# A change to a kernel

A Trainium2 kernel in Tile. Each change is traced through the code before it is run; then its result is given, and at the end why.

## The inputs

From the reference program:

~~~python
D_MODEL = 1024
BATCH = 1
SEQ = 512
DEPTH = 2
HG_HEADS = 4
HG_DIM = 64
HG_WIDTH = HG_HEADS * HG_DIM
HG_CHUNK = 64
ATT_HEADS = 4
ATT_DIM = 64
ATT_WIDTH = ATT_HEADS * ATT_DIM
IDX_HEADS = 8
IDX_DIM = 64
TOPK_MAX = 256
Q_BLOCK = 128
ROPE_THETA = 10000.0
SSM_HEADS = 8
SSM_HEADDIM = 64
SSM_WIDTH = SSM_HEADS * SSM_HEADDIM
SSM_GROUPS = 2
SSM_STATE = 128
SSM_CONV = 4
SSM_CHUNK = 128
CONV_CH = SSM_WIDTH + 2 * SSM_GROUPS * SSM_STATE
MIX_WIDTH = HG_WIDTH + ATT_WIDTH + SSM_WIDTH
IN_SPLITS = (HG_WIDTH, HG_WIDTH, HG_WIDTH, HG_WIDTH,
             ATT_WIDTH, ATT_DIM, ATT_DIM, IDX_HEADS * IDX_DIM, IDX_DIM, IDX_HEADS,
             SSM_WIDTH, CONV_CH, SSM_HEADS)
IN_WIDTH = (4 * HG_WIDTH + ATT_WIDTH + 2 * ATT_DIM + IDX_HEADS * IDX_DIM + IDX_DIM + IDX_HEADS
            + SSM_WIDTH + CONV_CH + SSM_HEADS)
D_FF = 2816
EPS = 1e-6
NEG_BIG = -1e30
kernel_name = "hybrid_hgrn2_dsa_ssd_macaron_adaln"
_drawn_inputs = setup_inputs
def setup_inputs(seed: int = 0) -> dict:
    key = jax.random.key(seed)
    ks = jax.random.split(key, 24)
    f32 = jnp.float32
    def nrm(k, shape, s):
        return jax.random.normal(k, shape, f32) * s
    x = nrm(ks[0], (BATCH, SEQ, D_MODEL), 1.0)
    c = nrm(ks[1], (BATCH, D_MODEL), 1.0)
    w_ada = nrm(ks[2], (DEPTH, D_MODEL, 9 * D_MODEL), 0.5 * D_MODEL ** -0.5)
    b_ada = nrm(ks[3], (DEPTH, 9 * D_MODEL), 0.02)
    norm_g = 1.0 + nrm(ks[4], (DEPTH, 3, D_MODEL), 0.05)
    w_ffn_gu = nrm(ks[5], (DEPTH, 2, D_MODEL, 2 * D_FF), D_MODEL ** -0.5)
    w_ffn_down = nrm(ks[6], (DEPTH, 2, D_FF, D_MODEL), D_FF ** -0.5)
    w_in = nrm(ks[7], (DEPTH, D_MODEL, IN_WIDTH), D_MODEL ** -0.5)
    w_out = nrm(ks[8], (DEPTH, MIX_WIDTH, D_MODEL), MIX_WIDTH ** -0.5)
    lb_logits = nrm(ks[9], (DEPTH, HG_WIDTH), 1.0)
    hg_norm_g = 1.0 + nrm(ks[10], (DEPTH, HG_WIDTH), 0.05)
    idx_k_norm_g = 1.0 + nrm(ks[11], (DEPTH, IDX_DIM), 0.05)
    idx_k_norm_b = nrm(ks[12], (DEPTH, IDX_DIM), 0.01)
    conv_w = nrm(ks[13], (DEPTH, SSM_CONV, CONV_CH), SSM_CONV ** -0.5)
    conv_b = nrm(ks[14], (DEPTH, CONV_CH), 0.01)
    dt0 = jnp.exp(jax.random.uniform(ks[15], (DEPTH, SSM_HEADS), f32, math.log(1e-3), math.log(1e-1)))
    dt_bias = dt0 + jnp.log(-jnp.expm1(-dt0))
    a_log = jnp.log(jax.random.uniform(ks[16], (DEPTH, SSM_HEADS), f32, 1.0, 16.0))
    d_skip = 1.0 + nrm(ks[17], (DEPTH, SSM_HEADS), 0.1)
    ssm_norm_g = 1.0 + nrm(ks[18], (DEPTH, SSM_WIDTH), 0.05)
    final_norm_g = 1.0 + nrm(ks[19], (D_MODEL,), 0.05)
    return {"x": x, "c": c, "w_ada": w_ada, "b_ada": b_ada, "norm_g": norm_g,
            "w_ffn_gu": w_ffn_gu, "w_ffn_down": w_ffn_down, "w_in": w_in, "w_out": w_out,
            "lb_logits": lb_logits, "hg_norm_g": hg_norm_g, "idx_k_norm_g": idx_k_norm_g,
            "idx_k_norm_b": idx_k_norm_b, "conv_w": conv_w, "conv_b": conv_b, "dt_bias": dt_bias,
            "a_log": a_log, "d_skip": d_skip, "ssm_norm_g": ssm_norm_g, "final_norm_g": final_norm_g}
def setup_inputs(seed=0):
    import zlib
    import numpy as np
    out = dict(_drawn_inputs(seed))
    spreads = {}
    factors = {'hg_norm_g': 7.421,
     'idx_k_norm_g': 8.0,
     'idx_k_norm_b': 8.0,
     'conv_b': 8.0,
     'd_skip': 3.173,
     'ssm_norm_g': 3.647}
    for name, (base, spread) in spreads.items():
        noise = np.random.default_rng([zlib.crc32(name.encode()), seed]).standard_normal(out[name].shape)
        drawn = base * np.exp(spread * noise) if base else spread * noise
        out[name] = __import__('jax').numpy.asarray(drawn.astype(out[name].dtype))
    for name, factor in factors.items():
        out[name] = (out[name] * factor).astype(out[name].dtype)
    return out
~~~

## The kernel

This version passes the check below. Parts that the changes do not touch are left out, as marked.

~~~python
import math
from contextlib import ExitStack
import numpy as np
import concourse.bacc as bacc
import concourse.bass as bass
import concourse.tile as tile
from concourse import mybir
from concourse.bass_utils import run_bass_kernel_spmd
F32 = mybir.dt.float32
F32R = mybir.dt.float32r
U8 = mybir.dt.uint8
AF = mybir.ActivationFunctionType
OP = mybir.AluOpType
AX = mybir.AxisListType
P = 128
D = 1024
S = 512
NF = D // P
NB = S // P
DEPTH = 2
DFF = 2816
NJ = DFF // P
EPS = 1e-6
NEG = -1e30
GONE = -3e38
TOPK = 128
IH = 8
AH = 4
SH = 8
WAHEAD = 3000
SEQ = "xwxwxwxxxxx"
WE = (1, 0, 0, 1)
KR = (3, 4)
NA = 8
SPACE = 1.0
LEVLAT = 11.0
ATTLAT = 9.0
IDXLAT = 3.6
HP = 500
ORD = 'thas'
DORD = 'hiqvc'
HOLD = 2.5
FP = (2,)
KT = (7, 10)
KO = (2, 3, 4, 5, 6, 7)
SLOTS = {"H": 16, "A": 14, "B": 19, "C": 18}
WBUF = 3
GF = (6, 7, 10, 11, 12, 13, 14, 15, 16, 17)
NU = 18
DSPLIT = ((0, 6), (6, 11))
LEVELS = (64, 32, 16, 8, 4, 2, 1)
C_UP, C_LOW, C_NEG, C_COSF, C_SINF, C_COST, C_SINT, C_END = 0, 128, 256, 384, 896, 1408, 1536, 1664
V_BADA, V_NG, V_HGG, V_SSG, V_CW, V_CB, V_DS, V_END = 0, 72, 96, 98, 102, 134, 142, 146
R_KG, R_KB, R_DTB, R_ALOG, R_END = 0, 64, 128, 136, 144
def body(nc, tc, A):
    ctx = ExitStack()
    with ctx:
        pool = lambda name, bufs, **kw: ctx.enter_context(tc.tile_pool(name=name, bufs=bufs, **kw))
        cp = pool("consts", 1)
        wp = pool("weights", 4)
        ap = pool("acts", 1)
        sp = pool("small", 2)
        pm = pool("psmm", 2, space=bass.MemoryType.PSUM)
        pq = pool("pssm", 2, space=bass.MemoryType.PSUM)
        V, ACT, PE, GP = nc.vector, nc.scalar, nc.tensor, nc.gpsimd
        def act(tag, name, dt=F32, shape=(P, S)):
            return ap.tile(list(shape), dt, name=name, tag="act" + tag, bufs=SLOTS[tag])
        def mm(name, shape=(P, S)):
            return pm.tile(list(shape), F32, name=name, tag="mm")
        def sm(name, shape=(P, S)):
            return pq.tile(list(shape), F32, name=name, tag="sm", bufs=2)
        def pair(name):
            return pq.tile([P, 2, S], F32, name=name, tag="pair", bufs=2)
        def blk(b):
            return slice(b * P, (b + 1) * P)
        with tc.high_priority(0):
            ident = cp.tile([P, P], F32, name="ident")
            nc.sync.dma_start(ident, A["ident"])
            cT = cp.tile([P, NF], F32, name="cT")
            nc.sync.dma_start(cT, A["cT"])
            vec = [cp.tile([P, V_END], F32, name=f"vec{l}") for l in range(DEPTH)]
            nc.sync.dma_start(vec[0], A["vecs"][0])
            X = []
            for f in range(NF):
                t = cp.tile([P, S], F32, name=f"x{f}")
                nc.sync.dma_start(t, A["xT"][:, f, :])
                X.append(t)
        cst = cp.tile([P, C_END], F32, name="cst")
# ... lines 89 to 95 left out
        fng = cp.tile([P, NF], F32, name="fng")
        masks = cp.tile([P, len(LEVELS), NB * 64], U8, name="masks")
        lbl = cp.tile([P, DEPTH, 2], F32, name="lbl")
        rows = [cp.tile([P, R_END], F32, name=f"rows{l}") for l in range(DEPTH)]
        def late_constants():
            nc.sync.dma_start(cst, A["cst"])
            nc.sync.dma_start(vec[1], A["vecs"][1])
            nc.sync.dma_start(fng, A["fng"])
            nc.sync.dma_start(lbl, A["lbl"])
            for l in range(DEPTH):
                nc.sync.dma_start(rows[l], A["rows"][l])
        ones = cp.tile([P, P], F32, name="ones")
        V.memset(ones, 1.0)
        mhalf = cp.tile([P, 16], F32, name="mhalf")
        V.memset(mhalf, -0.5)
        cond = cp.tile([P, NF], F32, name="cond")
        with tc.high_priority(0):
            ACT.activation(cond, cT, AF.Silu)
            crow = cp.tile([P, 2, S], F32, name="crow")
            for h in range(2):
                ps = mm("crowp")
                for k in range(4):
                    PE.transpose(ps[:, blk(k)], cond[:, 4 * h + k:4 * h + k + 1].to_broadcast([P, P]), ident)
                ACT.activation(crow[:, h], ps, AF.Copy)
        lbs = cp.tile([P, DEPTH, 2, 2], F32, name="lbs")
        def lower_bounds():
            w = cp.tile([P, 4, 2], F32, name="lbw")
            e0, e1, t0 = w[:, 0], w[:, 1], w[:, 2]
            V.tensor_tensor(t0, lbl[:, 0], lbl[:, 1], op=OP.max)
            V.tensor_tensor(e0, lbl[:, 0], t0, op=OP.subtract)
            V.tensor_tensor(e1, lbl[:, 1], t0, op=OP.subtract)
            ACT.activation(w[:, 0:2], w[:, 0:2], AF.Exp)
            V.tensor_add(t0, e0, e1)
            V.reciprocal(t0, t0)
            V.tensor_mul(e0, e0, t0)
            V.tensor_mul(e1, e1, t0)
            V.tensor_sub(lbs[:, 0, 0], e0, e0)
            V.tensor_add(t0, e0, e1)
            V.tensor_sub(lbs[:, 1, 0], t0, e0)
            for l in range(DEPTH):
                V.tensor_scalar(lbs[:, l, 1], lbs[:, l, 0], -1.0, 1.0, op0=OP.mult, op1=OP.add)
        mod = [cp.tile([P, NU, 4], F32, name=f"mod{l}") for l in range(DEPTH)]
        gsc = [cp.tile([P, 3, NF], F32, name=f"gsc{l}") for l in range(DEPTH)]
        gate_of = lambda l, i, f: mod[l][:, i * 6 + 4 + f // 4, f % 4:f % 4 + 1]
        shift_of = lambda l, i, f: mod[l][:, i * 6 + f // 2, 2 * (f % 2) + 1:2 * (f % 2) + 2]
        def ada(l, u, first=False):
            part = sp.tile([P, 4, 2], F32, name="adap", bufs=3)
            for q in range(8):
                c, h = divmod(q, 2)
                raw = act("C", "adaw")
                dma = nc.sync.dma_start(raw, A["wada"][l, u, q]).ins
                if first:
                    floor[1] = dma
                V.scalar_tensor_tensor(raw, raw, 1.0, crow[:, h], op0=OP.mult, op1=OP.mult,
                                       accum_out=part[:, c, h:h + 1])
                if first and q % 4 == 3:
                    ada_fin(l, u, part, (c - 1, c + 1))
                    yield
            if not first:
                ada_fin(l, u, part, (0, 4))
        def ada_fin(l, u, part, cs):
# ... lines 157 to 168 left out
        def ada_side(items):
            for it in items:
                if it:
                    for _ in ada(*it):
                        pass
                yield
        HS = S // 2
        half = lambda th: slice(th * HS, (th + 1) * HS)
        ssq_t = {}
        def sumsq(f, h=slice(0, S), tag="C", eng=GP):
            sq = act(tag, "sq")
            ACT.activation(sq[:, h], X[f][:, h], AF.Square)
            if f == 0:
                ssq_t["t"] = sq
            else:
                (eng if f < NF - 1 else V).tensor_add(ssq_t["t"][:, h], ssq_t["t"][:, h], sq[:, h])
        def update(f, ps, gate, nxt, done, h=slice(0, S)):
            V.scalar_tensor_tensor(X[f][:, h], ps[:, h], gate, X[f][:, h], op0=OP.mult, op1=OP.add)
            if done:
                sumsq(f, h)
            if nxt:
                xsplit(*nxt, f)
        def scaled_x(f, h):
            ACT.activation(X[f][:, h], X[f][:, h], AF.Copy, scale=fng[:, f:f + 1])
        def finish(h, prb):
            rb = act("C", "rb", shape=(P, HS))
            ACT.activation(rb, prb, AF.Copy)
            for f in range(0, NF, 2):
                t = act("C", "fin", shape=(P, 2, HS))
                V.tensor_mul(t[:, 0], X[f][:, h], prb)
                if f in FP:
                    GP.tensor_mul(t[:, 1], X[f + 1][:, h], rb)
                else:
                    V.tensor_mul(t[:, 1], X[f + 1][:, h], prb)
                (nc.sync, nc.scalar)[f // 2 % 2].dma_start(A["out"][:, f:f + 2, h], t)
        def rstd(bs, tag):
            n = len(bs)
            ps = tag("msps", (P, n))
            for i, b in enumerate(bs):
                PE.matmul(ps[:, i:i + 1], ssq_t["t"][:, blk(b)], ones[:, 0:1], start=True, stop=True)
            rs = sp.tile([P, n], F32, name="rs")
            ssq_t["mean"] = V.tensor_scalar(rs, ps, 1.0 / D, EPS, op0=OP.mult, op1=OP.add).ins
            GP.tensor_tensor(rs, rs, mhalf[:, :n], op=OP.pow)
            return rs
        def spread_rows(rs, tag):
            n = rs.shape[-1]
            rb = tag("rsb", (P, n * P))
            for i in range(n):
                PE.transpose(rb[:, blk(i)], rs[:, i:i + 1].to_broadcast([P, P]), ident)
            return rb
        def first_tiles():
            hh = [act("H", "hhi", F32R) for f in range(NF)]
            hl = [act("H", "hlo", F32R) for f in range(NF)]
            return hh, hl
        ahead = []
        def xsplit(l, i, f):
            hi, lo = act("H", "xhi", F32R), act("H", "xlo", F32R)
            g = gsc[l][:, i, f:f + 1]
            ACT.activation(hi, X[f], AF.Copy, scale=g)
            V.scalar_tensor_tensor(lo, X[f], g, hi.bitcast(F32), op0=OP.mult, op1=OP.subtract)
            ahead.append((hi, lo))
        def lead(l, i, ws, ps):
            ts = []
            with tc.high_priority(WAHEAD):
                for wh, wl, raw in ws:
                    r4 = raw.rearrange("p (a b m) -> p a b m", a=4, b=2)
                    GP.tensor_tensor(r4, r4,
                                     mod[l][:, i * 6:i * 6 + 4, 1::2][:, :, :, None].to_broadcast([P, 4, 2, P]),
                                     op=OP.mult)
                    r = act("A", "shw", shape=(P, P))
                    V.tensor_reduce(r, raw.rearrange("p (q m) -> p m q", q=NF), axis=AX.X, op=OP.add)
                    ts.append(r)
            pb = sm("pb", (P, 2))
            with tc.manual_schedule(engines={mybir.EngineType.PE}):
                for k, (xh, xl) in enumerate(ahead):
                    if k == KR[0]:
                        rs = rstd(range(NB), sm)
                    if k == KR[1]:
                        rb = act("C", "rb")
                        ACT.activation(rb, spread_rows(rs, sm), AF.Copy)
                    for (wh, wl, _), p in zip(ws, ps):
                        mm3(p, wh[:, blk(k)], wl[:, blk(k)], xh, xl, k == 0, k == NF - 1)
# ... lines 251 to 253 left out
            sb = sp.tile([P, 2], F32, name="sb")
            V.tensor_copy(sb, pb)
            hh, hl, tt = [], [], []
            with tc.manual_schedule(engines={mybir.EngineType.DVE}):
                for f in range(NF + 1):
                    if f < NF:
                        hi, t = act("H", "hhi", F32R), act("C", "ht")
                        V.scalar_tensor_tensor(t, X[f], gsc[l][:, i, f:f + 1], rb, op0=OP.mult, op1=OP.mult)
                        ACT.activation(hi, t, AF.Identity, bias=shift_of(l, i, f))
                        hh.append(hi)
                        tt.append(t)
                    if f:
# ... lines 266 to 268 left out
                        hl.append(lo)
            return hh, hl, sb, rb
        def weights(src, n, keep=False, eng=None):
            with tc.high_priority(max(0, min(WAHEAD, tc.cur_priority - floor[0]))):
                raw = wp.tile([P, n], F32, name="wraw", tag="wraw")
                nc.sync.dma_start(raw, src)
                hi = wp.tile([P, n], F32R, name="whi", tag="whi", bufs=WBUF)
                lo = wp.tile([P, n], F32R, name="wlo", tag="wlo", bufs=WBUF)
                ACT.activation(hi, raw, AF.Copy)
                (eng or V).tensor_sub(lo, raw, hi.bitcast(F32))
            return (hi, lo, raw) if keep else (hi, lo)
        clk = [0.0]
        def tick(us):
            clk[0] += us
        def weave(dense, chains):
            when = lambda e: e[0]() if callable(e[0]) else e[0]
            src, todo = [0.0, dense], [[0.0, g] for g in chains]
            while src or todo:
# ... lines 287 to 297 left out
                else:
                    todo.remove(e)
        def mm3(ps, wh, wl, xh, xl, first, last):
            tick(0.681)
            PE.matmul(ps, wh, xh, start=first, stop=False)
            PE.matmul(ps, wh, xl, start=False, stop=False)
            PE.matmul(ps, wl, xh, start=False, stop=last)
        floor = [0, None]
        def begin(pre):
            with tc.high_priority(0):
# ... lines 308 to 313 left out
                W = {}
                def product(k, j):
                    b = blk(k % 4)
                    for (wh, wl), ps in zip(W[j], pre[j]):
                        mm3(ps, wh[k // 4][:, b], wl[k // 4][:, b], hh[k], hl[k], k == 0, k == NF - 1)
                units = [ada(0, u, True) for u in range(4)]
                k = 0
                for step in SEQ:
                    if step == "x":
                        next(units[k // 2], None)
                        t = act("B", "ht")
                        GP.tensor_mul(t, X[k], rb)
                        g = dict(scale=gsc[0][:, 0, k:k + 1], bias=shift_of(0, 0, k))
                        ACT.activation(hh[k], t, AF.Identity, **g)
# ... lines 328 to 344 left out
        def first_weights(src, eng, big):
            raw = wp.tile([P, 1024], F32, name="wraw", tag="wraw")
            nc.sync.dma_start(raw, src)
            hi, lo = [], []
            if big:
                h = wp.tile([P, 1024], F32R, name="whi", tag="whi", bufs=WBUF)
                t = wp.tile([P, 1024], F32R, name="wlo", tag="wlo", bufs=WBUF)
# ... lines 352 to 354 left out
            for q in range(2):
                c = slice(q * 512, (q + 1) * 512)
                ACT.activation(hi[q], raw[:, c], AF.Copy)
                (V if eng else GP).tensor_sub(lo[q], raw[:, c], hi[q].bitcast(F32))
            return hi, lo
        def ffn(l, w, side, nxt):
            i = 2 * w
            n = NJ // 2
            pre = {}
            if l == 0 and i == 0:
                hh, hl = begin(pre)
            else:
                pre[0] = mm("pg"), sm("pu")
                hh, hl, sb, rb = lead(l, i, [weights(A["wgu"][l, w, 0, g], 1024, True) for g in range(2)], pre[0])
            for hf in range(2):
                ah, al = [], []
                for jj in range(n):
# ... lines 372 to 381 left out
                    a = act("C", "a")
                    if j == 0 and (l or i):
                        u = act("C", "u")
                        V.tensor_mul(a, pg, rb)
                        V.tensor_mul(u, pu, rb)
                        ACT.activation(a, a, AF.Silu, bias=sb[:, 0:1])
                        V.scalar_tensor_tensor(a, u, sb[:, 1:2], a, op0=OP.add, op1=OP.mult)
# ... lines 389 to 395 left out
                    al.append(lo)
                    if l == 0 and i == 0 and j == 0:
                        with tc.issue_after(floor[1]):
                            late_constants()
                    next(side, None)
                for f in range(NF):
                    pd = mm("pd")
                    ws = [weights(A["wdn"][l, w, hf, f, :, j0 * P:j1 * P], (j1 - j0) * P) for j0, j1 in DSPLIT]
                    def down(h, j0, j1):
                        for j in range(j0, j1):
                            g = j >= DSPLIT[1][0]
                            wh, wl = ws[g]
                            c = blk(j - DSPLIT[g][0])
                            mm3(pd[:, h], wh[:, c], wl[:, c], ah[j][:, h], al[j][:, h], j == 0, j == n - 1)
                    gate = gate_of(l, i, f)
                    if hf == 0 or nxt or f < NF - 1:
                        down(slice(0, S), 0, n)
                        update(f, pd, gate, nxt if hf else None, hf)
                        if hf and nxt is None:
                            scaled_x(f, slice(0, S))
                    else:
# ... lines 417 to 433 left out
        def bc(t, n, m):
            return t[:, :, None].to_broadcast([P, n, m])
        def bc(t, n, m):
            return t[:, :, None].to_broadcast([P, n, m])
        def mixer(l, nxt):
            iqp = pair("pq")
            iqp = [iqp[:, c] for c in range(2)]
            hh, hl, sb, rb = lead(l, 1, [weights(A["winF"][l, 2 + c], 1024, True) for c in range(2)], iqp)
            with tc.manual_schedule(engines={mybir.EngineType.PE}):
                mixer_woven(l, nxt, iqp, hh, hl, sb, rb)
        def mixer_woven(l, nxt, iqp, hh, hl, sb, rb):
            vc, rw = vec[l], rows[l]
# ... lines 446 to 448 left out
            b3 = lambda t: t.rearrange("p (b t) -> p b t", b=NB)
            def mark(k, lat):
                at[k] = clk[0] + lat
            def need(*ks):
                return lambda: max(at.get(k, math.inf) for k in ks)
            def need_pair(t=0.0):
                return lambda: max(t, min(pfree))
            def hold_pair(lat):
                pfree[pfree.index(min(pfree))] = clk[0] + lat
            def fm(c):
                wh, wl = weights(A["winF"][l, c], 1024, eng=GP if c in GF else None)
                ps = mm("pf")
                for k in range(NF):
                    mm3(ps, wh[:, blk(k)], wl[:, blk(k)], hh[k], hl[k], k == 0, k == NF - 1)
                    yield
                return ps
            def tm_group(name, n, kc, evac):
                ws = [weights(A[name][l, q], kc * n) for q in range(NF // kc)]
                for bp in range(2):
                    pp = mm("pt", (P, 2, n))
                    for kk in range(NF):
# ... lines 470 to 472 left out
                        for u in range(2):
                            b = 2 * bp + u
                            o = pp[:, u]
                            first = kk == 0 and u == 0
                            last = kk == NF - 1 and u == 1
                            g = dict(skip_group_check=True)
                            PE.matmul(o, hh[kk][:, blk(b)], wh[:, wk], start=first, stop=False, **g)
                            PE.matmul(o, hl[kk][:, blk(b)], wh[:, wk], start=False, stop=False, **g)
                            PE.matmul(o, hh[kk][:, blk(b)], wl[:, wk], start=False, stop=last, **g)
                        tick(0.72)
                        yield
                    evac(bp, pp)
            def rope_fm(ps, c=None, tag="A"):
                raw = act(tag, "rraw")
                if c is None:
                    ACT.activation(raw, ps, AF.Copy)
                else:
                    V.tensor_mul(raw, ps, rb)
                    ACT.activation(raw, raw, AF.Identity, bias=sb[:, c:c + 1])
                o = act(tag, "rope")
                for q in range(4):
                    d = q ^ 1
                    nc.scalar.dma_start(o[32 * q:32 * q + 32], raw[32 * d:32 * d + 32])
                V.tensor_tensor(o, o, sinF, op=OP.mult)
                GP.tensor_tensor(raw, raw, cosF, op=OP.mult)
                V.tensor_add(o, o, raw)
                return o
            kv = sp.tile([P, NB, 208], F32, name="kv", bufs=1)
            ak, av, ik, iw, dtr = (kv[:, :, c0:c1] for c0, c1 in ((0, 64), (64, 128), (128, 192), (192, 200), (200, 208)))
            iqr, aqr, kr_ = [], [], []
            def keys():
                V.tensor_scalar(iw, iw, IH ** -0.5 * 64 ** -0.5, None, op0=OP.mult)
                mean = sp.tile([P, NB], F32, name="lnm")
# ... lines 506 to 510 left out
                var = sp.tile([P, NB], F32, name="lnv")
                V.tensor_reduce(var, lsq, axis=AX.X, op=OP.add)
                V.tensor_scalar(var, var, 1.0 / 64, EPS, op0=OP.mult, op1=OP.add)
                GP.tensor_tensor(var, var, mhalf[:, :NB], op=OP.pow)
                V.tensor_tensor(ik, ik, bc(var, NB, 64), op=OP.mult)
                V.tensor_tensor(ik, ik, rw[:, None, R_KG:R_KG + 64].to_broadcast([P, NB, 64]), op=OP.mult)
                V.tensor_tensor(ik, ik, rw[:, None, R_KB:R_KB + 64].to_broadcast([P, NB, 64]), op=OP.add)
                t1 = sp.tile([P, NB, 32], F32, name="rt1")
# ... lines 519 to 523 left out
                    V.tensor_tensor(o1, x1, cosT, op=OP.mult)
                    V.tensor_tensor(o1, o1, t1, op=OP.subtract)
                    V.tensor_tensor(t1, x1, sinT, op=OP.mult)
                    V.tensor_tensor(o2, x2, cosT, op=OP.mult)
                    V.tensor_tensor(o2, o2, t1, op=OP.add)
                    ACT.activation(kr[:, :, 1], kr[:, :, 0], AF.Copy)
                    kr_.append(kr)
            xbc, sg, sz, vv = [], [], [], []
            kf, lf, hq = [], [], []
            def ropes():
                if not iqr:
                    iqr.extend(rope_fm(iqp[c], c) for c in range(2))
            def d_forget():
                for f in range(2):
                    ps = yield from fm(6 + f)
                    ropes()
                    k_, l_ = act("B", "kf"), act("B", "lf")
                    ACT.activation(l_, ps, AF.Sigmoid)
                    ACT.activation(k_, ps, AF.Sigmoid, scale=-1.0)
                    ub = lbs[:, l, 1, f:f + 1]
                    V.tensor_scalar(l_, l_, ub, lbs[:, l, 0, f:f + 1], op0=OP.mult, op1=OP.add)
                    V.tensor_scalar(l_, l_, 1e-30, None, op0=OP.max)
                    ACT.activation(k_, k_, AF.Copy, scale=ub)
                    kf.append(k_)
                    lf.append(l_)
                for f in range(2):
                    ACT.activation(lf[f], lf[f], AF.Ln)
                mark("hf", 4.0)
                for f in range(2):
                    t = act("B", "hq")
                    ACT.activation(t, (yield from fm(8 + f)), AF.Copy)
                    hq.append(t)
                mark("hq", 2.0)
            def d_index():
                def evac(bp, pp):
                    ACT.activation(kv[:, 2 * bp:2 * bp + 2], pp, AF.Copy)
                yield from tm_group("winB", 208, 4, evac)
                keys()
                ropes()
                mark("ik", 15.0)
                for c in range(2):
                    iqr.append(rope_fm((yield from fm(4 + c))))
                mark("iq", 7.0)
            def d_query():
                for c in range(2):
                    aqr.append(rope_fm((yield from fm(c)), None, "C"))
                mark("aq", 7.0)
            def d_value():
                vv[:] = [act("B", "vv", shape=(P, 2, 256)) for _ in range(2)]
                yield from tm_group("winV", 256, 4, lambda bp, pp: ACT.activation(vv[bp], pp, AF.Copy))
                mark("vv", 2.0)
            def d_conv():
                for f in range(NF):
                    ps = yield from fm(10 + f)
                    raw, t = act("C", "xraw"), act("C", "xbc")
                    cw = lambda i: vc[:, V_CW + i * 8 + f:V_CW + i * 8 + f + 1]
                    ACT.activation(raw, ps, AF.Copy)
                    ACT.activation(t, raw, AF.Identity, scale=cw(3), bias=vc[:, V_CB + f:V_CB + f + 1])
                    for s_ in range(1, 4):
                        V.scalar_tensor_tensor(t[:, s_:], raw[:, :S - s_], cw(3 - s_), t[:, s_:],
                                               op0=OP.mult, op1=OP.add)
                    ACT.activation(t, t, AF.Silu)
                    xbc.append(t)
                mark("xbc", 6.0)
            def dense():
                hold_pair(9.0)
                for c in DORD:
                    yield from dict(h=d_forget, i=d_index, q=d_query, v=d_value, c=d_conv)[c]()
                sz[:] = [act("C", "sz") for _ in range(NB)]
                for half in range(2):
                    def evac(bp, pp):
                        for u in range(2):
                            ACT.activation(sz[2 * bp + u][:, half * 256:half * 256 + 256], pp[:, u], AF.Silu)
                    yield from tm_group(f"winC{half}", 256, 4, evac)
                mark("sz", 2.0)
                sg[:] = [act("C", "sg", shape=(P, 2, 256)) for _ in range(2)]
                yield from tm_group("winG", 256, 4, lambda bp, pp: ACT.activation(sg[bp], pp, AF.Silu))
                mark("sg", 2.0)
                yield from first_out()
            selb = [None] * NB
            kT = []
            def topk():
                yield need("ik")
                for kr in kr_:
                    ps = sm("kTp")
# ... lines 609 to 613 left out
                    kT.append(t)
                mark("kT", 1.5)
                yield need("iq", "kT")
                ikT = kT[0]
                last = [0.0]
                for j in range(1, NB):
                    n = (j + 1) * P
                    acc = act("A", "iacc")
                    hs = 4 if j == 1 else 2
                    for h in range(0, IH, hs):
                        yield need_pair(last[0] + IDXLAT * hs / 2)
                        last[0] = clk[0]
                        pl = pair("ipl")
                        for i in range(hs):
# ... lines 628 to 630 left out
                        tick(0.2 + n * hs / 1200)
                        hold_pair(2.5)
                        for u in range(2):
                            rl = act("A", "irl")
                            ACT.activation(rl[:, :hs // 2 * n], pl[:, u, :hs // 2 * n], AF.Relu)
                            for i in range(hs // 2):
# ... lines 637 to 640 left out
                                else:
                                    ACT.activation(r, r, AF.Copy, scale=w)
                                    GP.tensor_tensor(acc[:, :n], acc[:, :n], r, op=OP.add)
                    GP.tensor_tensor(acc[:, blk(j)], acc[:, blk(j)], negm, op=OP.add)
                    selb[j] = acc
                    mark(f"idx{j}", 3.0)
            def select():
                for j in range(1, NB):
                    n = (j + 1) * P
                    yield need(f"idx{j}")
                    acc = selb[j]
                    m8 = sp.tile([P, 8], F32, name="m8")
# ... lines 653 to 660 left out
                    V.tensor_tensor(acc[:, blk(j)], acc[:, blk(j)], negm, op=OP.min)
                    mark(f"sel{j}", 3.0)
            Yhg = [None, None]
            def head_pair(name, kx, qx):
                ps = pair(name)
                for b in range(NB):
                    for u in range(2):
                        ph = slice(u * 64, u * 64 + 64)
                        PE.matmul(ps[:, u, blk(b)], kx[ph, blk(b)], qx[ph, blk(b)], start=True, stop=True)
                tick(1.15)
                hold_pair(HOLD)
                return ps
            def hgrn():
                yield need("hf")
                bf = []
                for f in range(2):
# ... lines 677 to 679 left out
                    bf.append(u)
                yield need("hq")
                q = hq
                v4 = lambda t, m: t.rearrange("p (g u m) -> p g u m", u=2, m=m)
                def level(m):
                    g = S // (2 * m)
                    xl = []
                    for f in range(2):
# ... lines 688 to 692 left out
                        ACT.activation(e, e, AF.Exp)
                        GP.tensor_tensor(ee[:, :, 0], ee[:, :, 0], ke[:, :, 0], op=OP.mult)
                        GP.tensor_tensor(ee[:, :, 1], ee[:, :, 1], qe[:, :, 1], op=OP.mult)
                        xl.append(e)
                    return xl
# ... lines 698 to 706 left out
                for li, m in enumerate(LEVELS):
                    xl = cur
                    for f in range(2):
                        yield need_pair(ready + 2.0 * f)
                        ps = head_pair("lsc", xl[f], xl[f])
                        for par in range(2):
                            V.copy_predicated(v4(Asc[par][f].rearrange("p b t -> p (b t)"), m)[:, :, 1],
                                              masks[:, li].rearrange("p (g m) -> p g m", m=m),
                                              v4(ps[:, par], m)[:, :, 1])
                        if f == 0 and li + 1 < len(LEVELS):
                            cur = level(LEVELS[li + 1])
                            nready = clk[0] + LEVLAT
                    ready = nready
                kd = [act("B", "kd", shape=(P, NB, P)) for _ in range(2)]
                for f in range(2):
# ... lines 722 to 724 left out
                    ACT.activation(e, e, AF.Exp)
                    GP.tensor_tensor(kf[f], kf[f], e, op=OP.mult)
                    ACT.activation(bf[f], bf[f], AF.Exp)
                    GP.tensor_tensor(q[f], q[f], bf[f], op=OP.mult)
                yield need_pair(clk[0] + 8.0)
                pkd = pair("pkd")
# ... lines 731 to 733 left out
                for f in range(2):
                    ACT.activation(kd[f], b3(pkd[:, f]), AF.Copy)
                mark("kd", 0.0)
                tick(0.9)
                hold_pair(3.0)
                St = [None, None]
                hss = sp.tile([P, NB, 4], F32, name="hss")
                for i in range(2):
                    Yhg[i] = act("B", "yhg", shape=(P, 2, 256))
                yield need("vv")
                last = 0.0
                for b in range(NB):
                    yield need_pair(last)
                    last = clk[0] + 7.0
                    hps = pair("hps")
                    po = hps[:, 0, :2 * P].rearrange("p (f c) -> p f c", f=2)
                    vb = vv[b // 2][:, b % 2]
                    if b < NB - 1:
                        for f in range(2):
                            PE.matmul(hps[:, 1, blk(f)], kd[f][:, b], vb[:, blk(f)], start=True, stop=True)
                    for f in range(2):
                        if b:
                            PE.matmul(po[:, f], q[f][:, blk(b)], St[f], start=True, stop=False,
                                      skip_group_check=True)
                        for u in range(2):
                            PE.matmul(po[:, f, u * 64:u * 64 + 64], Asc[u][f][:, b],
                                      vb[:, f * P + u * 64:f * P + u * 64 + 64], start=b == 0, stop=True,
                                      skip_group_check=True)
                    tick(1.8)
                    hold_pair(4.0)
                    if b < NB - 1:
                        for f in range(2):
                            pk = hps[:, 1, blk(f)]
                            sn = sp.tile([P, P], F32, name="hst", bufs=4)
                            GP.memset(sn, 0.0)
                            for u in range(2):
                                ph = slice(u * 64, u * 64 + 64)
                                if b == 0:
                                    V.tensor_copy(sn[ph, ph], pk[ph, ph])
                                else:
                                    V.scalar_tensor_tensor(sn[ph, ph], St[f][ph, ph],
                                                           bf[f][ph, b * P + P - 1:(b + 1) * P],
                                                           pk[ph, ph], op0=OP.mult, op1=OP.add)
                            St[f] = sn
                    o = Yhg[b // 2][:, b % 2]
                    ACT.activation(o, po.rearrange("p f c -> p (f c)"), AF.Copy)
                    sq = sp.tile([P, 4, 64], F32, name="hsq")
                    ACT.activation(sq, o.rearrange("p (h v) -> p h v", h=4), AF.Square)
                    V.tensor_reduce(hss[:, b], sq, axis=AX.X, op=OP.add)
                    V.tensor_scalar(hss[:, b], hss[:, b], 1.0 / 64, EPS, op0=OP.mult, op1=OP.add)
                    GP.tensor_tensor(hss[:, b], hss[:, b], mhalf[:, :4], op=OP.pow)
                    o3 = o.rearrange("p (h v) -> p h v", h=4)
                    V.tensor_tensor(o3, o3, bc(hss[:, b], 4, 64), op=OP.mult)
                mark("hgrn", 7.0)
            Yatt = []
            def attends():
                yield need("aq", "kT", "idx3")
                akT = kT[1]
                Yatt[:] = [act("A", "yatt", shape=(P, 2, 256)) for _ in range(2)]
                for j in range(NB):
                    n = (j + 1) * P
                    if j:
                        yield need(f"sel{j}")
                    bias = negm if j == 0 else selb[j][:, :n]
                    rsum = sp.tile([P, AH], F32, name="rsum")
                    po = sm("apo", (P, AH, 64))
                    hs = 4 if j < 2 else 2
                    for h0 in range(0, AH, hs):
# ... lines 802 to 807 left out
                        tick(0.2 + n * hs / 1200)
                        hold_pair(1.0 + hs)
                        pes = [act("A", "pexp") for _ in range(2)]
                        with tc.high_priority(HP):
                            for i in range(hs):
                                h = h0 + i
                                pe = pes[i % 2][:, i // 2 * n:i // 2 * n + n]
                                mx = sp.tile([P, 1], F32, name="amx", bufs=4)
# ... lines 816 to 831 left out
                        tick(0.22 * m)
                        hold_pair(2.0)
                        yield 3.5
                        for i in range(hs):
# ... lines 836 to 845 left out
            def ssd():
                yield need("xbc", "kd", "idx3")
                NH = NB * SH
                fl = lambda t: t.rearrange("p b h -> p (b h)")
                dt = sp.tile([P, NB, SH], F32, name="dt", bufs=1)
                V.tensor_tensor(dt, dtr, rw[:, None, R_DTB:R_DTB + SH].to_broadcast([P, NB, SH]), op=OP.add)
                u1 = sp.tile([P, NB, SH], F32, name="spu", bufs=1)
                u2 = sp.tile([P, NB, SH], F32, name="spv", bufs=1)
                u3 = sp.tile([P, NB, SH], F32, name="spw", bufs=1)
# ... lines 855 to 867 left out
                am = sp.tile([P, SH], F32, name="am")
                ACT.activation(am, rw[:, R_ALOG:R_ALOG + SH], AF.Exp)
                da = sp.tile([P, NB, SH], F32, name="da", bufs=1)
# ... lines 871 to 876 left out
                tick(0.7)
                hold_pair(2.0)
                acs = sp.tile([P, NB, SH], F32, name="acs", bufs=1)
                dec = sp.tile([P, 3, NB, SH], F32, name="dec", bufs=1)
# ... lines 881 to 883 left out
                for f in range(4):
                    GP.tensor_scalar(dsd[:, f], ident, vc[:, V_DS + f:V_DS + f + 1], None, op0=OP.mult)
                sss = sp.tile([P, NB, 2], F32, name="sss")
                def decays(b):
# ... lines 888 to 893 left out
                    tick(0.9)
                    hold_pair(4.0)
                    yield need_pair()
                    pxc = pair("pxc")
# ... lines 898 to 906 left out
                    if b < NB - 1:
# ... lines 908 to 910 left out
                        bt = sp.tile([P, 2, P], F32, name="bt")
                        ACT.activation(bt, pbt, AF.Copy)
                    hold_pair(3.0)
                    xdt = act("A", "xdt", shape=(P, SH, 64))
                    V.tensor_tensor(xdt, px.rearrange("p (h v) -> p h v", h=SH), bc(dt[:, b], SH, 64), op=OP.mult)
                    cbm = sp.tile([P, 2, P], F32, name="cbm")
# ... lines 917 to 927 left out
                def outputs(b, prev, xdt, bt, mts, ready):
# ... lines 929 to 938 left out
                    if b < NB - 1:
                        GP.tensor_tensor(xdt, xdt, bc(dec[:, 1, b], SH, 64), op=OP.mult)
                    if b:
                        yb = act("A", "yss")
                        for g in range(2):
                            PE.matmul(pf[:, g * 256:(g + 1) * 256], xbc[6 + g][:, blk(b)],
                                      prev[:, g * 4:g * 4 + 4], start=True, stop=True)
                        tick(0.87)
                        y3 = yb.rearrange("p (h v) -> p h v", h=SH)
                        V.tensor_tensor(y3, pf.rearrange("p (h v) -> p h v", h=SH), bc(dec[:, 0, b], SH, 64), op=OP.mult)
                        V.tensor_add(yb, yb, py)
                        V.tensor_mul(sz[b], sz[b], yb)
                        yb = sz[b]
                    else:
                        yb = sz[b]
                        V.tensor_mul(yb, py, sz[b])
                    hold_pair(4.0)
                    Yss.append(yb)
                    for g in range(2):
                        sq = sp.tile([P, 256], F32, name="ssq", bufs=1)
                        ACT.activation(sq, yb[:, g * 256:(g + 1) * 256], AF.Square, accum_out=sss[:, b, g:g + 1])
                    V.tensor_scalar(sss[:, b], sss[:, b], 1.0 / 256, EPS, op0=OP.mult, op1=OP.add)
                    GP.tensor_tensor(sss[:, b], sss[:, b], mhalf[:, :2], op=OP.pow)
                    for g in range(2):
                        yg = yb[:, g * 256:(g + 1) * 256]
                        V.tensor_scalar(yg, yg, sss[:, b, g:g + 1], None, op0=OP.mult)
                    if b < NB - 1:
                        yield 4.5
                        pst = mm("pst", (P, SH, 64))
                        for g in range(2):
                            PE.matmul(pst[:, g * 4:g * 4 + 4], bt[:, g], xdt[:, g * 4:g * 4 + 4], start=True, stop=True)
                        tick(0.87)
                        nx = act("C", "prev", shape=(P, SH, 64))
                        if b == 0:
                            ACT.activation(nx, pst, AF.Copy)
                        else:
                            GP.tensor_tensor(nx, prev, bc(dec[:, 2, b], SH, 64), op=OP.mult)
                            V.tensor_add(nx, nx, pst)
                        prev = nx
                    return prev
                nxt_ = yield from decays(0)
                yield need("sz")
                prev = None
                for b in range(NB):
# ... lines 983 to 986 left out
            def ycols(f, b):
                if f >= 4:
                    return Yss[b][:, blk(f - 4)]
                return (Yhg if f < 2 else Yatt)[b // 2][:, b % 2, blk(f % 2)]
            yh, yl = {}, {}
            def ysplit(f0, tag):
# ... lines 993 to 996 left out
                tick(0.9)
                hold_pair(3.0)
                for f in (f0, f0 + 1):
                    ps = pp[:, f - f0]
                    hi, lo = act(tag, "yhi", F32R), act(tag, "ylo", F32R)
                    if f in (2, 3):
                        ACT.activation(hi, ps, AF.Copy)
                        V.tensor_sub(lo, ps, hi.bitcast(F32))
                    else:
                        c = V_HGG + f if f < 2 else V_SSG + f - 4
                        sc = vc[:, c:c + 1]
                        ACT.activation(hi, ps, AF.Copy, scale=sc)
                        V.scalar_tensor_tensor(lo, ps, sc, hi.bitcast(F32), op0=OP.mult, op1=OP.subtract)
                    yh[f], yl[f] = hi, lo
            def project(ks, tile, load, nxt, last):
                for f in range(NF):
                    wh, wl, off = load(f)
                    ps = tile("po")
                    for i, k in enumerate(ks):
                        w = blk(off + i)
                        mm3(ps, wh[:, w], wl[:, w], yh[k], yl[k], i == 0, i == len(ks) - 1)
                        yield
                    update(f, ps, gate_of(l, 1, f), nxt, last)
            def first_out():
                yield need("hgrn")
                for i in range(2):
                    V.tensor_tensor(Yhg[i], Yhg[i], sg[i], op=OP.mult)
                yield need_pair(clk[0] + 2.0)
                ysplit(0, "B")
                yield 2.0
                held = []
                def load(f):
                    if f % 4 == 0:
                        held[:] = weights(A["woutA"][l, f // 4], 1024)
                    return (*held, f % 4 * 2)
# ... lines 1032 to 1038 left out
        U = lambda l, *r: [(l, u) for u in r]
# ... lines 1040 to 1045 left out
        for l in range(DEPTH):
            ffn(l, 0, ada_side(sides.get((l, 0), [])), (l, 1))
            if l == 0:
                with tc.high_priority(WAHEAD):
                    for h in range(2):
                        mraw = wp.tile([P, 4, NB * 64], F32, name="mraw", tag="wraw")
# ... lines 1052 to 1057 left out
def constants():
# ... lines 1059 to 1071 left out
    for li, m in enumerate(LEVELS):
        t = i.reshape(-1, 2, m)[:, 1].reshape(-1)[None, :]
        s = i[:, None]
        masks[:, li] = np.tile((s // (2 * m) == t // (2 * m)) & (s % (2 * m) < m), (1, NB))
    return cst, masks
def lay_out(x, c, w_ada, b_ada, norm_g, w_ffn_gu, w_ffn_down, w_in, w_out, lb_logits, hg_norm_g,
            idx_k_norm_g, idx_k_norm_b, conv_w, conv_b, dt_bias, a_log, d_skip, ssm_norm_g, final_norm_g):
    C = np.ascontiguousarray
    fm = lambda v: v.reshape(-1, P).T
    I = {}
# ... lines 1082 to 1108 left out
    F = np.concatenate([aq, iq, hf, hq, sxbc], axis=2)
    I["winF"] = C(F.reshape(DEPTH, NF, P, 18, P).transpose(0, 3, 2, 1, 4).reshape(DEPTH, 18, P, 1024))
    def tm(parts, kc):
        w = np.concatenate(parts, axis=2)
        n = w.shape[2]
        return C(w.reshape(DEPTH, NF // kc, kc, P, n).transpose(0, 1, 3, 2, 4).reshape(DEPTH, NF // kc, P, kc * n))
# ... lines 1115 to 1126 left out
def build(I):
    nc = bacc.Bacc("TRN2", target_bir_lowering=False, num_devices=1,
                   dynamic_dma_scratch_size=2048)
    A = {k: nc.dram_tensor(k, v.shape, mybir.dt.from_np(v.dtype), kind="ExternalInput").ap() for k, v in I.items()}
    A["out"] = nc.dram_tensor("out", (P, NF, S), F32, kind="ExternalOutput").ap()
    with tile.TileContext(nc, schedule_with_timeline_sim=True) as tc:
        body(nc, tc, A)
    if not nc.is_finalized():
        nc.finalize()
    return nc
def kernel(**inputs):
    I = lay_out(**{k: np.asarray(v) for k, v in inputs.items()})
    nc = build(I)
    r = run_bass_kernel_spmd(nc, [I], core_ids=[0])
    out = r.results[0]["out"]
    return np.ascontiguousarray(out.transpose(1, 0, 2).reshape(D, S).T)[None]
~~~

## The check

Each version is built for the chip and then run in the instruction-level simulator with its race detector on. The run must end, and the outputs must be finite and agree with the reference within bounds. A version can fail by a data race, a semaphore race, a deadlock, NaN or inf, wrong values, a read of memory that it has not written, or a refusal by the build. The simulator fills memory that was never written with NaN and refuses most reads of bytes that still belong to an earlier tile. Tile gives a tile its slot at its first write; tiles of one tag take their slots in the order in which the code first writes them, while other ready work may be reordered; a deadlock over slots is found when the kernel is built. The race detector takes semaphore waits and drains, with what follows from them, as order. Queue order serves between TensorE's matmuls and transposes, except in the row-tile case below; on another engine it does not order a compute instruction's write after an earlier compute instruction's read, whatever the distance. It also counts as data races, when nothing orders them, two engines on one PSUM bank and 32-partition quadrant, reads included; two matmuls from different row tiles of one tiling mode into one bank and quadrant; and two Pool instructions in which different Q7 cores both read or both write the same 16 partitions, the cores being counted from each operand's start partition. A wait on an engine's compute instruction covers its earlier compute instructions. Most reads of SBUF or PSUM bytes last written under another tensor's name are refused, padding included.

## Change 1, to the kernel above

~~~diff
--- before.py
+++ after.py
@@ -30,7 +30,7 @@
 WAHEAD = 3000
 SEQ = "xwxwxwxxxxx"
 WE = (1, 0, 0, 1)
-KR = (3, 4)
+KR = (4, 5)
 NA = 8
 SPACE = 1.0
 LEVLAT = 11.0
@@ -40,12 +40,13 @@
 ORD = 'thas'
 DORD = 'hiqvc'
 HOLD = 2.5
+RES = 5
 FP = (2,)
 KT = (7, 10)
 KO = (2, 3, 4, 5, 6, 7)
 SLOTS = {"H": 16, "A": 14, "B": 19, "C": 18}
 WBUF = 3
-GF = (6, 7, 10, 11, 12, 13, 14, 15, 16, 17)
+GF = (6, 7, 8, 9, 10, 11, 12, 13, 14, 15, 16, 17)
 NU = 18
 DSPLIT = ((0, 6), (6, 11))
 LEVELS = (64, 32, 16, 8, 4, 2, 1)
@@ -117,6 +118,9 @@
                 for k in range(4):
                     PE.transpose(ps[:, blk(k)], cond[:, 4 * h + k:4 * h + k + 1].to_broadcast([P, P]), ident)
                 ACT.activation(crow[:, h], ps, AF.Copy)
+        hst = [[cp.tile([P, P], F32, name="hst") for _ in range(2)] for _ in range(2)]
+        for t in hst[0] + hst[1]:
+            GP.memset(t, 0.0)
         lbs = cp.tile([P, DEPTH, 2, 2], F32, name="lbs")
         def lower_bounds():
             w = cp.tile([P, 4, 2], F32, name="lbw")
@@ -487,7 +491,7 @@
                 if c is None:
                     ACT.activation(raw, ps, AF.Copy)
                 else:
-                    V.tensor_mul(raw, ps, rb)
+                    tc.keep_in_program_order(V.tensor_mul(raw, ps, rb))
                     ACT.activation(raw, raw, AF.Identity, bias=sb[:, c:c + 1])
                 o = act(tag, "rope")
                 for q in range(4):
@@ -536,7 +540,6 @@
             def d_forget():
                 for f in range(2):
                     ps = yield from fm(6 + f)
-                    ropes()
                     k_, l_ = act("B", "kf"), act("B", "lf")
                     ACT.activation(l_, ps, AF.Sigmoid)
                     ACT.activation(k_, ps, AF.Sigmoid, scale=-1.0)
@@ -549,6 +552,7 @@
                 for f in range(2):
                     ACT.activation(lf[f], lf[f], AF.Ln)
                 mark("hf", 4.0)
+                ropes()
                 for f in range(2):
                     t = act("B", "hq")
                     ACT.activation(t, (yield from fm(8 + f)), AF.Copy)
@@ -586,7 +590,7 @@
                     xbc.append(t)
                 mark("xbc", 6.0)
             def dense():
-                hold_pair(9.0)
+                hold_pair(16.0)
                 for c in DORD:
                     yield from dict(h=d_forget, i=d_index, q=d_query, v=d_value, c=d_conv)[c]()
                 sz[:] = [act("C", "sz") for _ in range(NB)]
@@ -764,8 +768,7 @@
                     if b < NB - 1:
                         for f in range(2):
                             pk = hps[:, 1, blk(f)]
-                            sn = sp.tile([P, P], F32, name="hst", bufs=4)
-                            GP.memset(sn, 0.0)
+                            sn = hst[b % 2][f]
                             for u in range(2):
                                 ph = slice(u * 64, u * 64 + 64)
                                 if b == 0:
@@ -953,6 +956,8 @@
                         yb = sz[b]
                         V.tensor_mul(yb, py, sz[b])
                     hold_pair(4.0)
+                    if b == NB - 1:
+                        mark("tail", 0.0)
                     Yss.append(yb)
                     for g in range(2):
                         sq = sp.tile([P, 256], F32, name="ssq", bufs=1)
@@ -1010,6 +1015,8 @@
                     yh[f], yl[f] = hi, lo
             def project(ks, tile, load, nxt, last):
                 for f in range(NF):
+                    if not last and f == RES:
+                        yield need("tail")
                     wh, wl, off = load(f)
                     ps = tile("po")
                     for i, k in enumerate(ks):
~~~

### Trace

1. The hunks in order.
   - `KR = (4, 5)`: the k positions in `lead` at which `rstd` and `spread_rows` are issued (PE, `sm` banks).
   - `RES = 5`: a new constant, read in `project`.
   - `GF` gains 8 and 9: `weights` for `fm(8)` and `fm(9)` does its `lo` subtraction on Pool (tags `wraw`, `whi`, `wlo`).
   - `hst`: four [128, 128] F32 tiles from `cp`, all with `name="hst"`, each cleared by `GP.memset`.
   - `rope_fm`: `tc.keep_in_program_order` around the PSUM-reading multiply.
   - `d_forget`: `ropes()` moves from after the first `fm(6 + f)` to after `mark("hf", 4.0)`. It reads the `iqp` pair, tag `pair`, 2 slots.
   - `hold_pair(9.0)` becomes 16.0.
   - `hgrn`: `sn = hst[b % 2][f]` replaces a rotating `sp` tile with `bufs=4` and its memset.
   - `outputs`: `mark("tail", 0.0)` at b = 3.
   - `project`: `yield need("tail")` at f = 5 when `last` is false.

2. `KR`. The loop `for k, (xh, xl) in enumerate(ahead)` has k from 0 to 7. At k = 4, `rs = rstd(range(NB), sm)` runs. At k = 5, `spread_rows(rs, sm)` reads `rs`, and `rb` is written. The first printed use of `rb` is in the `for f in range(NF + 1)` loop, after the k loop. Both positions exist and keep their order. `pb = sm(...)` and the two others draw on tag `sm`, in the same order as before. Does the shift strand an `sm` bank? At l = 0, i = 0 `lead` is not called; elsewhere `pre[0]` may hold an `sm` bank as `pu`. The sequence of `sm` requests is unchanged, with only mm3 groups moved between them. Closed by `if k == KR[1]` still following `if k == KR[0]`. Lines 251 to 253 are left out.

3. `GF`. `(eng or V).tensor_sub(lo, raw, hi.bitcast(F32))` with `eng=GP` has `lo`, `raw` and `hi` all in pool `wp`, which is SBUF. The Trainium skill's PSUM page bars Pool from PSUM only. All three start at partition 0 and span 128, so each Q7 core keeps to its own 16 partitions. This closes.

4. `hst` allocation. Which slot does each of the four tiles use? `cp = pool("consts", 1)` has one buffer per tag. The call gives no `tag` and no `bufs`:
   `hst = [[cp.tile([P, P], F32, name="hst") for _ in range(2)] for _ in range(2)]`.
   A default tag must therefore separate or join them. The kernel's own text shows what that default follows. `X` is filled by `t = cp.tile([P, S], F32, name=f"x{f}")`: eight tiles live to the end of the kernel in a `bufs=1` pool under one variable `t`. They can coexist only because the names x0 to x7 give eight tags. `vec`, `rows`, `mod` and `gsc` likewise carry `{l}` in the name. Conversely, the removed `sp.tile([P, P], F32, name="hst", bufs=4)` and `name="amx", bufs=4` repeat one name to rotate over four slots, so an equal name means a shared tag. The four new tiles hence share tag "hst" with one slot, 512 bytes per partition.

5. First trips with that slot. The loop `for t in hst[0] + hst[1]: GP.memset(t, 0.0)` visits T0 = hst[0][0], T1 = hst[0][1], T2 = hst[1][0], T3 = hst[1][1].
   - memset T0: the slot is free and T0 takes it at this first write.
   - memset T1: needs the slot of tag "hst", which T0 holds until every accessor of T0 is done.
   - T0's accessors: in `hgrn`, b = 0, f = 0, `V.tensor_copy(sn[ph, ph], pk[ph, ph])`; at b = 1, `PE.matmul(po[:, f], q[f][:, blk(b)], St[f], ...)` and `V.scalar_tensor_tensor` read it as `St[0]`; at b = 2 it is written again; at b = 3 PE reads it. `hst` is built outside the `for l in range(DEPTH)` loop, so the same accesses recur at l = 1.

6. Is there truly a cycle, or could T0 finish its whole life and then hand the slot over? At l = 0, b = 0, f = 1, `sn = hst[0][1]` is T1. At b = 1, PE issues the f = 0 group and then the f = 1 group with `St[1]` = T1, under `tc.manual_schedule(engines={mybir.EngineType.PE})`. T0's b = 3 matmul comes after that in PE's fixed order, so it waits for the matmul reading T1. That matmul waits for T1's writes, T1's first write waits for the slot, and the slot waits for T0's b = 3 matmul and the l = 1 ones.
   Even without the fixed PE order, the b = 3 outputs of layer 0 feed `Yhg`, `ysplit(0, "B")`, `project` and `update(f, ps, ...)` into X, and layer 1's inputs come from X. T0's l = 1 accesses thus depend on T1's l = 0 data. The cycle closes for every ordering of ready work. T2 and T3 queue behind the same slot.

7. The rotation itself, taken as if four slots existed. b = 0 writes hst[0], b = 1 writes hst[1] reading hst[0], b = 2 writes hst[0] reading hst[1]; b = 3 writes none. Only the diagonal blocks `sn[ph, ph]` are written, so the off-diagonal zeros from the startup memset would persist. The overwrite at b = 2 follows PE's read at b = 1 through Tile's dependency tracking. The values would hold, so the fault lies in the allocation alone.

8. `ropes()` later and `hold_pair(16.0)`. `iqp` holds one of two `pair` slots until the multiplies read it. Two `fm` groups tick 2 × 8 × 0.681 = 10.9 µs, below 16.0, so the modelled hold covers the longer life. `hgrn` starts with `yield need("hf")`, and no yield lies between `mark("hf", 4.0)` and `ropes()`. `topk` needs "ik", marked later still. A second pair request ahead of the `iqp` readers is thus not emitted by these chains. `keep_in_program_order` wraps one instruction; its effect is not shown, and it changes no operand.

9. `need("tail")`. `at.get(k, math.inf)` makes the chain wait until the mark. In `dense`, `mark("sz", 2.0)` precedes `first_out`, and `ssd` waits on "xbc", "kd", "idx3" and "sz", all marked before `first_out` resumes. Could the pause hold a slot that `ssd` needs? It comes before `load(f)` and `tile("po")` at f = 5, so no new bank is held; `held` from f = 4 stays, in the `wp` pool. The printed `ssd` lines draw tags A and C, while `ysplit(0, "B")` holds B. `outputs` marks "tail" at b = 3 without needing `dense`. `weave` is partly left out, but `first_out` already yields such a callable at "hgrn". No cycle is seen here.

10. Weighing. Steps 2, 3, 7, 8 and 9 leave nothing certain. Steps 4 to 6 give a slot cycle present on every schedule: four same-named tiles in the `bufs=1` pool `consts`, the second memset waiting for the release of the first tile, whose later accesses depend on the second. The scheduler should meet it while building, before any simulated instruction. The forecast is a deadlock over the "hst" slot.

Verdict before the run: it deadlocks (chance of passing: 4 in 100).

### Result

The version deadlocked.

~~~text
DeadlockException: Deadlock detected!
Tile hst_122 (needed by I-126, InstMemset from kernel.py::123) is waiting for a slot of tag 'hst' (without tag= or offset=, a tile's tag is its name) of pool 'consts' (bufs=1); all of that tag's slots are held by hst_121.
Tile whi_4895 (needed by I-4897, InstActivation from kernel.py::281) is waiting for a slot of tag 'whi' (without tag= or offset=, a tile's tag is its name) of pool 'weights' (bufs=3); all of that tag's slots are held by whi_4661, whi_4743, whi_4827.
Tile wraw_5277 (needed by I-5278, InstDMACopy from kernel.py::278) is waiting for a slot of tag 'wraw' (without tag= or offset=, a tile's tag is its name) of pool 'weights' (bufs=4); all of that tag's slots are held by wraw_4893, wraw_4899, wraw_5073, wraw_5079.
If the tiles on a line above must be live at the same time, raise bufs= for their tag or give some of them another tag.
  line 1146, in kernel: nc = build(I)
  line 1139, in build: with tile.TileContext(nc, schedule_with_timeline_sim=True) as tc:
~~~

## Trying a fix

Steps 4 to 6 found this fault: hst_122, the second tile cleared at line 123, waits for the one slot of tag 'hst' in pool 'consts' (bufs=1), held by hst_121. The whi and wraw lines name other tags, likely queued behind it. A repair can supply four slots, here through four names.

~~~diff
--- before.py
+++ after.py
@@ -119,5 +119,5 @@
                     PE.transpose(ps[:, blk(k)], cond[:, 4 * h + k:4 * h + k + 1].to_broadcast([P, P]), ident)
                 ACT.activation(crow[:, h], ps, AF.Copy)
-        hst = [[cp.tile([P, P], F32, name="hst") for _ in range(2)] for _ in range(2)]
+        hst = [[cp.tile([P, P], F32, name=f"hst{i}{f}") for f in range(2)] for i in range(2)]
         for t in hst[0] + hst[1]:
             GP.memset(t, 0.0)
~~~

The names hst00, hst01, hst10 and hst11 give four tags of one slot each, so no memset waits for another tile. The four tiles take 2 KiB per partition, as the removed rotation with bufs=4 did, so the space total should match the passing kernel. A second fault may hide behind the first: the later ropes() call or the pause at "tail" may bring a slot cycle over whi or wraw, since parts of weave are left out. Chance of passing: 83 in 100.

The patched version passed the check.

The pass confirms that four separate tags remove the slot cycle and that the `whi` and `wraw` waits went with it, with those two tags unpatched. The patch cures the fault for the check, adds no order and gives up no part of the change. It does not prove the `KR`, `ropes()`, `hold_pair` or "tail" hunks one by one, and the patched version was not run on a chip.

## Why change 1 failed

In a pool with `bufs=1`, two tiles that must be live together need different tags or a larger `bufs=` for their shared tag, and without `tag=` or `offset=` a tile's tag is its name; the message states that default. Before the change, `sp.tile([P, P], F32, name="hst", bufs=4)` gave the same name four slots and drew a new tile at each use, so a slot came free after its last reader.

On a chip. The build stops while the instructions are being ordered, so no program exists and nothing reaches a chip.

The trace in hindsight. Steps 4 to 6 decided it and hold: an equal name, one slot, and later accesses of the first tile that depend on the second.

Step 9 is looser than it reads. That all four marks come before `first_out` resumes from `need("tail")` does not by itself rule out a cycle, since "kd" and "idx3" are marked by `hgrn` and `topk`, not by `dense`. "kd" precedes the "hgrn" mark that `first_out` needs, while no printed line ties "idx3" to it.

Step 9 also says that `outputs` marks "tail" without needing `dense`. That is true only of what `dense` does after the pause: `outputs` reads `xbc` and `sz`, which `dense` fills before `first_out`. Its list of the tags that `ssd` draws is short too, since the printed lines also call `pair("pxc")` and `mm("pst", ...)`, and parts of `ssd` are left out.

The pass of the patched version settles the doubts on `KR`, `ropes()`, `hold_pair(16.0)` and `need("tail")` together, for the check. Steps 2 and 9 touched left-out lines of `lead` and `weave`.

To carry over. When rotating tiles are turned into persistent ones made in a comprehension in a `bufs=1` pool, check that each tile live at the same time has its own name or tag, or that their shared tag has a large enough `bufs=`, because the tag defaults to the name.
